# A change to a kernel

A Trainium2 kernel in raw Bass. Each change is traced through the code before it is run; then its result is given, and at the end why.

## The inputs

From the reference program:

~~~python
D_MODEL = 1024
BATCH = 1
SEQ = 2048
DEPTH = 1
GDN_HEADS = 4
GDN_DK = 128
GDN_DV = 128
CONV_K = 4
CHUNK = 64
ATTN_HEADS = 8
ATTN_DH = 64
DILATED_PAIRS = ((128, 1), (512, 4), (2048, 16))
QBLK = 128
NUM_BUCKETS = 32
REL_MAX_DIST = 2048
N_GROUPS = 4
EXPERTS_PER_GROUP = 8
N_EXPERTS = N_GROUPS * EXPERTS_PER_GROUP
TOP_K = 2
D_EXPERT = 256
MOE_BLK = 128
EPS = 1e-6
NEG_INF = -1e30
GDN_QK_W = GDN_HEADS * GDN_DK
GDN_V_W = GDN_HEADS * GDN_DV
ATTN_W = ATTN_HEADS * ATTN_DH
MIX_W = GDN_V_W + ATTN_W
GDN_CONV_W = 2 * GDN_QK_W + GDN_V_W
IN_COLS = GDN_CONV_W + GDN_V_W + 2 * GDN_HEADS + 3 * ATTN_W
kernel_name = "hybrid_gdn_dilated_attn_hmoe_block"
_drawn_inputs = setup_inputs
def setup_inputs(seed: int = 0) -> dict:
    key = jax.random.key(seed)
    ks = jax.random.split(key, 22)
    f32 = jnp.float32
    D = D_MODEL
    def nrm(k, shape, scale):
        return jax.random.normal(k, shape, f32) * scale
    dt = jnp.exp(jax.random.uniform(ks[8], (DEPTH, GDN_HEADS), f32, math.log(1e-3), math.log(1e-1)))
    return {
        "x": nrm(ks[0], (BATCH, SEQ, D), 1.0),
        "c": nrm(ks[1], (BATCH, D), 1.0),
        "w_ada": nrm(ks[2], (DEPTH, D, 6 * D), 0.5 * D ** -0.5),
        "b_ada": nrm(ks[3], (DEPTH, 6 * D), 0.02),
        "norm_mix": 1.0 + nrm(ks[4], (DEPTH, D), 0.02),
        "w_in": nrm(ks[5], (DEPTH, D, IN_COLS), D ** -0.5),
        "w_conv": nrm(ks[6], (DEPTH, CONV_K, GDN_CONV_W), CONV_K ** -0.5),
        "a_log": jnp.log(jax.random.uniform(ks[7], (DEPTH, GDN_HEADS), f32, 1.0, 16.0)),
        "dt_bias": dt + jnp.log(-jnp.expm1(-dt)),
        "gdn_norm": 1.0 + nrm(ks[9], (DEPTH, GDN_DV), 0.02),
        "attn_norm": 1.0 + nrm(ks[10], (DEPTH, ATTN_W), 0.02),
        "w_out": nrm(ks[11], (DEPTH, MIX_W, D), MIX_W ** -0.5),
        "rel_bias": nrm(ks[12], (NUM_BUCKETS, ATTN_HEADS), 0.5),
        "norm_ffn": 1.0 + nrm(ks[13], (DEPTH, D), 0.02),
        "w_router_group": nrm(ks[14], (DEPTH, D, N_GROUPS), D ** -0.5),
        "w_router_expert": nrm(ks[15], (DEPTH, D, N_EXPERTS), D ** -0.5),
        "w_gate": nrm(ks[16], (DEPTH, N_EXPERTS, D, D_EXPERT), D ** -0.5),
        "w_up": nrm(ks[17], (DEPTH, N_EXPERTS, D, D_EXPERT), D ** -0.5),
        "w_down": nrm(ks[18], (DEPTH, N_EXPERTS, D_EXPERT, D), D_EXPERT ** -0.5),
        "norm_final": 1.0 + nrm(ks[19], (D,), 0.02),
    }
def setup_inputs(seed=0):
    import zlib
    import numpy as np
    out = dict(_drawn_inputs(seed))
    spreads = {}
    factors = {'norm_mix': 3.374,
     'gdn_norm': 4.375,
     'attn_norm': 3.958,
     'norm_ffn': 2.683,
     'norm_final': 2.801}
    for name, (base, spread) in spreads.items():
        noise = np.random.default_rng([zlib.crc32(name.encode()), seed]).standard_normal(out[name].shape)
        drawn = base * np.exp(spread * noise) if base else spread * noise
        out[name] = __import__('jax').numpy.asarray(drawn.astype(out[name].dtype))
    for name, factor in factors.items():
        out[name] = (out[name] * factor).astype(out[name].dtype)
    return out
~~~

## The kernel

This version passes the check below. Parts that the changes do not touch are left out, as marked.

~~~python
import concourse.bass as bass
from concourse import mybir
from contextlib import ExitStack, contextmanager
F32 = mybir.dt.float32
I32 = mybir.dt.int32
U32 = mybir.dt.uint32
ALU = mybir.AluOpType
ACT = mybir.ActivationFunctionType
AX = mybir.AxisListType
P = 128
T = 2048
NT = T // P
D = 1024
KD = D // P
EPS = 1e-6
# ... lines 16 to 18 left out
GW = GH * P
CONV = 4
NCONV = 3 * GH
AH = 8
DH = 64
AW = AH * DH
BR = ((1, 16), (4, 4), (16, 1))
NB = len(BR)
BIAS_W = 384
NE = 32
# ... lines 29 to 31 left out
NBLK = 2 * T // P + NE
# ... lines 33 to 44 left out
C_BLK = C_IOTA + NE
C_TOK = C_BLK + NBLK
C_END = C_TOK + NT
def bucket_constants():
# ... lines 49 to 68 left out
    one = np.zeros((NE, NB, BIAS_W), np.float32)
    off = np.full((AH, NB, BIAS_W), NEG, np.float32)
    for n, (dil, _) in enumerate(BR):
# ... lines 72 to 80 left out
class Chain:
# ... lines 82 to 88 left out
    def loop(self, times, per):
        start, self.n = self.base + self.n, 0
        with self.eng.Fori(0, times) as i:
            self.base = i * per + start
            yield i
            assert self.n == per, (self.n, per)
        self.base, self.n = start + times * per, 0
class Signal:
    def __init__(self, sem, step, credit):
        self.inc, self.step, self.credit = (sem, step), step, credit
    def n(self, n):
        return self.inc[0], n * self.step + self.credit * self.step
class Room:
# ... lines 102 to 110 left out
    def sb(self, name, shape, dt=F32):
        return self.ctx.enter_context(self.nc.sbuf_tensor(f"{self.tag}_{name}", shape, dt))
    def plain(self, name):
        self.sem_list.append(self.nc.alloc_semaphore(name=f"{self.tag}_{name}"))
        return self.sem_list[-1]
    def sig(self, name, step=1, credit=1):
        s = Signal(self.plain(name), step, credit)
        self.all.append(s)
        return s
    def sigs(self, name, n=2, step=1, credit=1):
        return [self.sig(f"{name}{k}", step, credit) for k in range(n)]
# ... lines 122 to 127 left out
def one_tile(ap, i):
    return ap[:, bass.ds(i, 1), :].rearrange("p a n -> p (a n)")
def one(ap, i):
    r = ap[(bass.ds(i, 1),) + (slice(None),) * (ap.ndim - 1)]
    names = " ".join("bcde"[:ap.ndim - 2])
    return r.rearrange(f"a p {names} -> (a p) {names}")
def condition_and_project(nc, m, a):
    HALVES = 2
    KH = KD // HALVES
    NW, NX = 3, 3
# ... lines 138 to 143 left out
    with Room(nc, "cp") as R:
# ... lines 145 to 154 left out
        junk = R.sb("junk", [P, D])
        eps = R.sb("eps", [P, 1])
        ss = R.sb("ss", [P, NX])
        ps = m.ps
        S = R.sigs
        c_in, cst_in, wt_in, nrm_in = R.sig("c_in", 16), R.sig("cst_in", 16), R.sig("wt_in", 16), R.sig("nrm_in", 16)
        w_in, bb_in, x_in = S("w_in", NW, 16), S("bb_in", 2, 16), S("x_in", NX, 16)
        z_out, v_out = S("z_out", 2, 16), S("v_out", 2, 16)
        eps_set, w_used, acc_ready, sum_done, mod_ready, gain_ready = (R.sig(n) for n in ("eps_set", "w_used", "acc_ready", "sum_done", "mod_ready", "gain_ready"))
        std_ready, xg_ready, h_ready, tr_done, ht_ready = (R.sig(n) for n in ("std_ready", "xg_ready", "h_ready", "tr_done", "ht_ready"))
        a_done, b_done, c_done, za_ready, zb_ready, vb_ready, vc_ready, ba_ready = (R.sig(n) for n in ("a_done", "b_done", "c_done", "za_ready", "zb_ready", "vb_ready", "vc_ready", "ba_ready"))
        dve_self, act_self = R.plain("dve_self"), R.plain("act_self")
        gain, shift, gain2 = m.mod[:, D:2 * D], m.mod[:, 0:D], m.mod[:, 4 * D:5 * D]
        with R.block() as block:
# ... lines 169 to 285 left out
            def _(dve):
                link = Chain(dve, dve_self)
                V = nc.vector
                def weigh(n):
                    blk, half = n // HALVES, n % HALVES
                    to = acc[:, blk % 2, :]
# ... lines 292 to 294 left out
                    for k in range(KH):
                        by = ct[:, half * KH + k:half * KH + k + 1]
# ... lines 297 to 352 left out
def project_channels(nc, m, a):
# ... lines 354 to 356 left out
    HIST = CONV - 1
    AHEAD = (NCONV + 1) * GROUPS
    with Room(nc, "pc") as R:
# ... lines 360 to 372 left out
        junk = R.sb("junk", [P, 2, GW])
# ... lines 374 to 378 left out
        ps = m.ps
        ROWS, KKQ, KT, VT, NTB = 2, 3, 5, 6, 7
        SUM, LAST = 5, 6
        S = R.sigs
        small_in, zeroed = R.sig("small_in", 16), R.sig("zeroed")
        y_ready, sp_ready, g_ready, sums_done, diff_ready, eg_ready, nbe_ready = (R.sig(n) for n in ("y_ready", "sp_ready", "g_ready", "sums_done", "diff_ready", "eg_ready", "nbe_ready"))
# ... lines 385 to 395 left out
        last = ps[:, LAST, 0:NT * GH]
# ... lines 397 to 411 left out
        with R.block() as block:
# ... lines 413 to 504 left out
            def _(pool):
                def decays(c):
                    b = c % 2
                    if c >= 2:
                        pool.wait_ge(*rows_done.n(c - 1))
                    nc.gpsimd.tensor_tensor(h4(gu[:, b, :]), c4(C_UI), m.g[:, c, :].unsqueeze(2).to_broadcast([P, GH, P]), ALU.mult).then_inc(*gu_ready.inc)
                def decayed_q(c):
                    b = c % 2
                    pool.wait_ge(*qkv_in[b].n(c // 2 + 1))
                    pool.wait_ge(*erow_ready.n(c + 1))
                    nc.gpsimd.tensor_tensor(qg[:, b, :], qg[:, b, :], qkv[:, b, 0:GH, :].rearrange("p h n -> p (h n)"), ALU.mult).then_inc(*qg_ready.inc)
                pool.wait_ge(*g_ready.n(1))
                decays(0)
                for c in range(NT):
                    if c + 1 < NT:
                        decays(c + 1)
                    decayed_q(c)
            @block.tensor
            def _(pe):
# ... lines 524 to 531 left out
                def sums():
# ... lines 533 to 536 left out
                def rows(c):
# ... lines 538 to 584 left out
            def _(act):
                link = Chain(act, act_self)
                def take_group(n):
                    ch, g = n // GROUPS, n % GROUPS
                    b = ch % 2
                    if ch < NCONV:
                        to = pre[:, b, HIST:]
                        if g == 0 and ch >= 2:
                            act.wait_ge(*cv_ready.n(ch - 1))
                    else:
                        to = cv[:, b, :]
# ... lines 596 to 652 left out
            def _(dve):
# ... lines 654 to 722 left out
                def solve(columns):
                    for j in columns:
                        rest, row = SB - 1 - j, j + 1
                        to = tmp[:, 0:rest * row].rearrange("p (i j) -> p i j", j=row)
# ... lines 727 to 753 left out
def deltanet(nc, m, a):
    with Room(nc, "gd") as R:
# ... lines 756 to 764 left out
        gain = R.sb("gain", [P, P])
        eps = R.sb("eps", [P, 1])
        ps = m.ps
        Y, ZZ, ZT, KS, U, DS, O = 0, 1, 2, 3, 4, 5, 6
        S = R.sigs
        gain_in, later_in, zeroed, eps_set = R.sig("gain_in", 16), R.sig("later_in", 16), R.sig("zeroed"), R.sig("eps_set")
# ... lines 771 to 773 left out
        o_done, o_ready, osq_ready, std_ready, rstd_ready, y_out_ready = (R.sig(n) for n in ("o_done", "o_ready", "osq_ready", "std_ready", "rstd_ready", "y_out_ready"))
# ... lines 775 to 787 left out
        with R.block() as block:
# ... lines 789 to 850 left out
            def _(pool):
# ... lines 852 to 862 left out
                for c in range(NT):
# ... lines 864 to 871 left out
                    nc.gpsimd.tensor_tensor(h4(o[:, b, :]), h4(o[:, b, :]), st[:, b, :].unsqueeze(2).to_broadcast([P, GH, P]), ALU.mult).then_inc(*y_out_ready.inc)
            @block.tensor
            def _(pe):
# ... lines 875 to 909 left out
                def outputs(c):
# ... lines 911 to 917 left out
                    if c >= 2:
                        pe.wait_ge(*o_ready.n(c - 1))
# ... lines 920 to 938 left out
            def _(act):
                act.wait_ge(*eps_set.n(1))
                nc.scalar.activation(nrm[:, :, :], m.ssq[:, :, :], ACT.Sqrt, bias=eps[:, :]).then_inc(*nstd_ready.inc)
                act.wait_ge(*nrm_ready.n(2))
                for c in range(NT):
# ... lines 944 to 956 left out
                    nc.scalar.copy(o[:, b, :], ps[:, O + b, :]).then_inc(*o_ready.inc)
                    act.wait_ge(*osq_ready.n(c + 1))
                    nc.scalar.activation(st[:, b, :], st[:, b, :], ACT.Sqrt, bias=eps[:, :], scale=1.0 / P).then_inc(*std_ready.inc)
            @block.vector
            def _(dve):
                nc.vector.memset(eps[:, :], EPS).then_inc(*eps_set.inc)
# ... lines 963 to 965 left out
                nc.vector.reciprocal(nrm[:, :, :], nrm[:, :, :]).then_inc(*nrm_ready.inc)
                dve.wait_ge(*nrm_ready.n(1))
                nc.vector.tensor_scalar(nrm[:, :, 0:GH], nrm[:, :, 0:GH], float(P) ** -0.5, None, ALU.mult).then_inc(*nrm_ready.inc)
# ... lines 969 to 1021 left out
def bias_tables(nc, m, a):
    with Room(nc, "bt") as R:
# ... lines 1024 to 1026 left out
        rows = R.sb("rows", [AH, NB * BIAS_W])
# ... lines 1028 to 1030 left out
        ps = m.ps
        with R.block() as block:
            @block.sync
            def _(sp):
                sp.dma_start(rel[:, :], a["rel_bias"]).then_inc(*small_in.inc)
                sp.dma_start(hot[:, :], a["bucket_one"]).then_inc(*small_in.inc)
                sp.dma_start(off[:, :], a["bucket_off"]).then_inc(*small_in.inc)
                sp.wait_ge(*rows_ready.n(NB))
                sp.dma_start(m.bias_d, rows[:, :]).then_inc(*rows_out.inc)
                sp.wait_ge(*rows_out.n(1))
                for n in range(NB):
                    src = bass.AP(m.bias_d.tensor, n * BIAS_W, [[1, P], [NB * BIAS_W, AH], [1, 2 * P]])
                    sp.dma_start(flip[:, n, :, :], src).then_inc(*flip_in.inc)
            @block.tensor
            def _(pe):
                pe.wait_ge(*small_in.n(3))
                for n in range(NB):
                    nc.tensor.matmul(ps[0:AH, n, 0:BIAS_W], rel[:, :], hot[:, n * BIAS_W:(n + 1) * BIAS_W], start=True, stop=True).then_inc(*rows_done.inc)
                pe.wait_ge(*flip_in.n(NB))
                for n in range(NB):
                    pe.wait_ge(*read.n(n))
                    for h in range(0, AH, 2):
                        last = nc.tensor.matmul(ps[:, 4 + h // 2, :], m.cst[:, C_FLIP:C_FLIP + P], flip[:, n, h:h + 2, :].rearrange("p h k -> p (h k)"), start=True, stop=True)
                    last.then_inc(*done.inc)
            @block.vector
            def _(dve):
                for n in range(NB):
                    dve.wait_ge(*rows_done.n(n + 1))
                    s = slice(n * BIAS_W, (n + 1) * BIAS_W)
                    nc.vector.tensor_tensor(rows[:, s], ps[0:AH, n, 0:BIAS_W], off[:, s], ALU.add).then_inc(*rows_ready.inc)
                for n in range(NB):
                    dve.wait_ge(*done.n(n + 1))
                    nc.vector.tensor_copy(m.bias[:, n, :, :].rearrange("p h k -> p (h k)"), ps[:, 4:8, :].rearrange("p b n -> p (b n)")).then_inc(*read.inc)
def attention(nc, m, a):
# ... lines 1065 to 1075 left out
        for run in RUNS:
# ... lines 1077 to 1089 left out
        (u0, _, _, types, _), i, j = unit
# ... lines 1091 to 1094 left out
        (_, branch, _, _, first), i, j = unit
        return branch, BR[branch][0], first(i, j)
    with Room(nc, "at") as R:
# ... lines 1098 to 1105 left out
        ps = m.ps
        later_in = R.sig("later_in", 16)
        v_in, out = R.sigs("v_in", 2, 16), R.sigs("out", 2, 16)
        q_ready, k_ready, o_ready = R.sigs("q_ready"), R.sigs("k_ready"), R.sigs("o_ready")
        s_done, s_read, max_ready, p_ready = R.sigs("s_done", credit=3), R.sigs("s_read"), R.sigs("max_ready"), R.sigs("p_ready")
        pt_done, pt_ready, pv_done = R.sigs("pt_done", credit=2), R.sigs("pt_ready"), R.sigs("pv_done", credit=3)
        with R.block() as block:
            @block.sync
            def _(sp):
                for unit, prev in units(sp):
# ... lines 1116 to 1125 left out
                    if prev:
# ... lines 1127 to 1129 left out
                        sp.wait_ge(*o_ready[b].n(n + 1))
# ... lines 1131 to 1135 left out
            def _(pool):
                for unit, prev in units(pool):
                    if unit:
                        b, n, n2 = numbers(unit)
                        lo = first_key(unit)
                        branch, dil, first = place(unit)
                        pool.wait_ge(*s_done[1].n(n2 - 2))
                        nc.gpsimd.tensor_copy(qb[:, b, :, :], qk[:, 0:STEPS, bass.DynSlice(first, P, step=dil)]).then_inc(*q_ready[b].inc)
                        nc.gpsimd.tensor_copy(kb[:, b, :, lo:], qk[:, STEPS:, bass.DynSlice(first - (P - lo) * dil, 2 * P - lo, step=dil)]).then_inc(*k_ready[b].inc)
            @block.tensor
            def _(pe):
# ... lines 1147 to 1166 left out
                def sums(unit, s):
                    b, n, n2 = numbers(unit)
                    e, c = s % 2, n2 + s // 2
                    if s == 0:
                        pe.wait_ge(*v_in[b].n(n + 1))
                        pe.wait_ge(*o_ready[b].n(n))
# ... lines 1173 to 1193 left out
            def _(dve):
                for unit, prev in units(dve):
                    if unit:
                        b, n, n2 = numbers(unit)
                        lo = first_key(unit)
                        for s in range(STEPS):
                            e, c = s % 2, n2 + s // 2
                            dve.wait_ge(*s_done[e].n(c + 1))
                            dve.wait_ge(*pt_done[e].n(c - 1))
                            nc.vector.scalar_tensor_tensor(p[:, s, :, lo:], ps[:, 2 * e:2 * e + 2, lo:2 * P], DH ** -0.5, m.bias[:, unit[0][1], 2 * s:2 * s + 2, lo:], ALU.mult, ALU.add).then_inc(*s_read[e].inc)
                            dve.wait_ge(*s_read[e].n(c + 1))
                            nc.vector.tensor_reduce(low[:, b, 2 * s:2 * s + 2], p[:, s, :, lo:], AX.X, ALU.max, negate=True).then_inc(*max_ready[e].inc)
                    if prev:
                        b, n, n2 = numbers(prev)
                        dve.wait_ge(*pv_done[1].n(n2 + 2))
                        dve.wait_ge(*p_ready[1].n(n2 + 2))
                        dve.wait_ge(*out[b].n(n))
                        nc.vector.tensor_copy(o[:, b, AW:], low[:, b, :])
                        nc.vector.tensor_copy(o[:, b, 0:AW], ps[:, 6 + b, :]).then_inc(*o_ready[b].inc)
# ... lines 1213 to 1238 left out
def after(b, q):
    return 1 - b, q + b
def before(b, q):
    return 1 - b, q - 1 + b
# ... lines 1243 to 1250 left out
def mix_out(nc, m, a):
    OW = AW + 2 * AH
    with Room(nc, "mo") as R:
        w = m.w_out
        wr = R.sb("wr", [P, KD, NG + NE])
        gain = R.sb("gain", [P, AW])
        eps = R.sb("eps", [P, 1])
# ... lines 1258 to 1264 left out
        ss = R.sb("ss", [P, 2, 2])
        yt = R.sb("yt", [P, 2, KD, P])
        h = R.sb("h", [P, 2, D])
        ht = R.sb("ht", [P, 2, KD, P])
        junk = R.sb("junk", [P, D])
        ps = m.ps
        S = R.sigs
        w_in, eps_set = R.sig("w_in", 16), R.sig("eps_set")
        tile_in, x_in = S("tile_in", 2, 16), S("x_in", 2, 16)
# ... lines 1274 to 1280 stand in the diff
        dve_self, act_self = R.plain("dve_self"), R.plain("act_self")
        gate, gain2, shift2 = m.mod[:, 2 * D:3 * D], m.mod[:, 4 * D:5 * D], m.mod[:, 3 * D:4 * D]
        with R.block() as block:
            @block.sync
            def _(sp):
                sp.dma_start(gain[:, :], row_bc(a["attn_norm"], AW)).then_inc(*w_in.inc)
                sp.dma_start(wr[:, :, :], a["w_router"]).then_inc(*w_in.inc)
                def load_y(t, b, q):
                    sp.wait_ge(*yt_done[b].n(q))
                    sp.dma_start(y[:, b, 0:GW], one(m.y_d, t)).then_inc(*tile_in[b].inc)
                    src = m.o_d[:, bass.ds(t, 1), :, :].rearrange("n a p w -> p (n a) w")
                    sp.dma_start(o[:, b, :, :], src).then_inc(*tile_in[b].inc)
                def load_x(t, b, q):
                    sp.wait_ge(*x2_ready[b].n(q))
                    sp.dma_start(x[:, b, :], one(a["x"], t)).then_inc(*x_in[b].inc)
                load_y(0, 0, 0)
                load_y(1, 1, 0)
                with sp.Fori(0, NT // 2 - 1) as i:
                    for b in range(2):
                        load_x(2 * i + b, b, i)
                        load_y(2 * i + (2 + b), b, i + 1)
                for b in range(2):
                    load_x(NT - 2 + b, b, NT // 2 - 1)
            @block.tensor
            def _(pe):
# ... lines 1306 to 1309 left out
                def turn_y(b, q):
                    pe.wait_ge(*y_ready[b].n(q + 1))
                    b1, q1 = before(b, q)
                    pe.wait_ge(*yt_ready[b1].n(q1 + 1))
                    transposes(y[:, b, :], 0, yt_done[b])
                def turn_h(b, q):
                    pe.wait_ge(*h_ready[b].n(q + 1))
                    b1, q1 = before(b, q)
                    pe.wait_ge(*lg_ready[b1].n(q1 + 1))
                    transposes(h[:, b, :], 6, ht_done[b])
                def logits(b, q):
                    pe.wait_ge(*ht_ready[b].n(q + 1))
# ... lines 1322 to 1343 left out
            def _(dve):
                link = Chain(dve, dve_self)
                nc.vector.memset(eps[:, :], EPS).then_inc(*eps_set.inc)
                dve.wait_ge(*w_in.n(2))
                def put_together(b, q):
# ... lines 1349 to 1352 left out
                    nc.vector.tensor_tensor(wt[:, b, :, :], lo[:, b, :].unsqueeze(1).to_broadcast([P, NB, AH]), low, ALU.subtract).then_inc(*diff_ready[b].inc)
# ... lines 1354 to 1363 left out
                    nc.vector.tensor_tensor(o[:, b, 0, 0:AW], o[:, b, 0, 0:AW], o[:, b, 2, 0:AW], ALU.add).then_inc(*sum_ready[b].inc)
                    dve.wait_ge(*sq_ready[b].n(q + 1))
                    link(nc.vector.reciprocal(ss[:, b, 0:1], ss[:, b, 0:1]))
                    nc.vector.scalar_tensor_tensor(y[:, b, GW:2 * GW], o[:, b, 0, 0:AW], ss[:, b, 0:1], gain[:, :], ALU.mult, ALU.mult).then_inc(*y_ready[b].inc)
                def residual(b, q):
                    dve.wait_ge(*w_done[b].n(q + 1))
                    link(nc.vector.tensor_tensor(x2(b, q), ps[:, 2 + 2 * b:4 + 2 * b, :].rearrange("p n w -> p (n w)"), gate, ALU.mult))
                    dve.wait_ge(*x_in[b].n(q + 1))
                    nc.vector.tensor_tensor(x2(b, q), x2(b, q), x[:, b, :], ALU.add).then_inc(*x2_ready[b].inc)
                    dve.wait_ge(*xsq_ready[b].n(q + 1))
                    link(nc.vector.reciprocal(ss[:, b, 1:2], ss[:, b, 1:2]))
                    dve.wait_ge(*h_out[b].n(q))
                    dve.wait_ge(*ht_done[b].n(q))
# ... lines 1377 to 1393 left out
            def _(act):
                link = Chain(act, act_self)
                act.wait_ge(*eps_set.n(1))
                act.wait_ge(*w_in.n(2))
                def put_together(b, q):
                    act.wait_ge(*diff_ready[b].n(q + 1))
                    nc.scalar.activation(wt[:, b, :, :], wt[:, b, :, :], ACT.Exp).then_inc(*exp_ready[b].inc)
                    act.wait_ge(*sum_ready[b].n(q + 1))
                    link(nc.scalar.activation(junk[:, 0:AW], o[:, b, 0, 0:AW], ACT.Square, accum_out=ss[:, b, 0:1]))
                    nc.scalar.activation(ss[:, b, 0:1], ss[:, b, 0:1], ACT.Sqrt, bias=eps[:, :], scale=1.0 / AW).then_inc(*sq_ready[b].inc)
# ... lines 1404 to 1407 left out
                def take_ht(b, q):
                    act.wait_ge(*ht_done[b].n(q + 1))
                    act.wait_ge(*lg_done[b].n(q))
                    nc.scalar.copy(ht[:, b, :, :].rearrange("p k n -> p (k n)"), ps[:, 6:8, :].rearrange("p k n -> p (k n)")).then_inc(*ht_ready[b].inc)
                def take_logits(t, b, q):
                    act.wait_ge(*lg_done[b].n(q + 1))
                    nc.scalar.copy(m.lg[:, bass.ds(t * (NG + NE), NG + NE)], ps[:, 6, 0:NG + NE]).then_inc(*lg_ready[b].inc)
                def residual(t, b, q):
# ... lines 1416 to 1421 stand in the diff
                take_yt(0, 0)
                put_together(1, 0)
                for t, b, q in steps(lambda times: link.loop(times, 4)):
                    early = is_tile(t, 0) or is_tile(t, 1)
                    late = is_tile(t, NT - 2) or is_tile(t, NT - 1)
                    if not is_tile(t, NT - 1):
                        take_yt(*after(b, q))
# ... lines 1429 to 1438 left out
                take_logits(NT - 2, 0, q)
                residual(NT - 1, 1, q)
                take_ht(1, q)
# ... lines 1442 to 1447 stand in the diff
    BIG = 64.0
    with Room(nc, "ro") as R:
        gm = R.sb("gm", [P, NT])
# ... lines 1451 to 1457 left out
        idx = R.sb("idx", [P, NT])
# ... lines 1459 to 1468 left out
        cmp = R.sb("cmp", [P, NBLK, NE])
        some = R.sb("some", [P, NE])
        rank = R.sb("rank", [P, NE])
        first = R.sb("first", [P, NE + 1])
        none = R.sb("none", [P, NE])
        started = R.sb("started", [P, NBLK])
# ... lines 1475 to 1482 stand in the diff
        both_ready, ranks_done, zero_set, zero_out, pos_ready = R.sig("both_ready"), R.sig("ranks_done"), R.sig("zero_set"), R.sig("zero_out", 16), R.sig("pos_ready")
        tok_out, tok_in = R.plain("tok_out"), R.sig("tok_in", 16)
        tok_all = R.sig("tok_all")
        lg = m.lg[:, :].rearrange("p (t n) -> p t n", n=LW)
        gl = lg[:, :, 0:NG]
        def over(ap, n):
            return ap.unsqueeze(2).to_broadcast([P, ap.shape[1], n])
        def iota(n):
            return m.cst[:, C_IOTA:C_IOTA + n].unsqueeze(1).to_broadcast([P, NT, n])
        with R.block() as block:
# ... lines 1493 to 1501 stand in the diff
                link = Chain(dve, dve_self)
                V = nc.vector
                def first_of(one_hot, values, top, n):
                    link(V.tensor_tensor(one_hot, values, over(top, n), ALU.is_equal))
                    link(V.tensor_scalar(one_hot, one_hot, -BIG, BIG, ALU.mult, ALU.add))
# ... lines 1507 to 1514 stand in the diff
                dve.wait_ge(*gexp_ready.n(1))
                link(V.tensor_reduce(gs[:, :], eg[:, :, :], AX.X, ALU.add))
                link(V.tensor_scalar(gone[:, :, :], gone[:, :, :], -NEG, NEG, ALU.mult, ALU.add))
                for g in range(NG):
                    ins = V.tensor_tensor(el[:, :, g * EG:(g + 1) * EG], lg[:, :, NG + g * EG:NG + (g + 1) * EG], gone[:, :, g:g + 1].to_broadcast([P, NT, EG]), ALU.add)
# ... lines 1520 to 1542 left out
                link(V.tensor_tensor(el[:, :, :], el[:, :, :], pad[:, :].unsqueeze(1).to_broadcast([P, NT, NE]), ALU.add))
                for n in range(2):
                    link(V.tensor_tensor(t1[:, :, :], el[:, :, :], hot[:, n, :, :], ALU.mult))
                    link(V.tensor_reduce(destf[:, n, :], t1[:, :, :], AX.X, ALU.add))
                link(V.tensor_copy(m.dest[:, :, :], destf[:, :, :]))
                link(V.tensor_scalar(part[:, :, :], m.dest[:, :, :], 7, None, ALU.arith_shift_right))
# ... lines 1549 to 1555 stand in the diff
                link(V.tensor_tensor(rank[:, :], rank[:, :], some[:, :], ALU.mult))
                iota_n = m.cst[:, C_IOTA:C_IOTA + NE].unsqueeze(2).to_broadcast([P, NE, NE])
                link(V.tensor_scalar(rank[:, :], rank[:, :], -1.0, None, ALU.add))
                link(V.tensor_tensor(sq[:, :, :], iota_n, rank[:, :].unsqueeze(1).to_broadcast([P, NE, NE]), ALU.is_equal))
                link(V.tensor_tensor(sq2[:, :, :], sq[:, :, :], m.cst[:, C_IOTA:C_IOTA + NE].unsqueeze(1).to_broadcast([P, NE, NE]), ALU.mult))
# ... lines 1561 to 1585 left out
            def _(act):
                act.wait_ge(*gsub_ready.n(1))
                nc.scalar.activation(eg[:, :, :], eg[:, :, :], ACT.Exp).then_inc(*gexp_ready.inc)
                act.wait_ge(*esub_ready.n(1))
                nc.scalar.activation(e2[:, :], e2[:, :], ACT.Exp).then_inc(*eexp_ready.inc)
            @block.tensor
            def _(pe):
                pe.wait_ge(*both_ready.n(1))
                rows = both[:, :, :].rearrange("p t e -> p (t e)")
                nc.tensor.matmul(ps[:, 0, :], m.cst[:, C_US:C_US + P], rows, start=True, stop=True)
                nc.tensor.matmul(ps[:, 1, :], m.ones, rows, start=True, stop=True).then_inc(*ranks_done.inc)
            @block.gpsimd
# ... lines 1598 to 1613 stand in the diff
        wd = R.sb("wd", [P, 2 * (DE // P) * D])
        sg = R.sb("sg", [P, 2, DE])
        hid = R.sb("hid", [P, 2, DE])
        hidt = R.sb("hidt", [P, 2, DE // P, P])
        y = R.sb("y", [P, 2, D])
        zero = R.sb("zero", [P, D])
# ... lines 1620 to 1631 stand in the diff
            pairs = eng.value_load(m.pairs[0:1, 0:1], min_val=1, max_val=NBLK // 2 - 1)
            yield 0, 0, 0, True, False
            with eng.Fori(0, NBLK // 2 - 1) as i:
                with eng.If(i < pairs):
                    yield i * 2 + 1, 1, i, False, False
                    yield i * 2 + 2, 0, i + 1, False, False
            yield pairs * 2 + 1, 1, pairs, False, True
# ... lines 1639 to 1644 stand in the diff
                        free = sp.value_load(m.by_expert[0:1, 1, bass.ds(2 * i + b, 1)], min_val=0, max_val=NBLK)
                        sp.wait_ge(*gu_done.n(free))
                        sp.dma_start(wgu[:, b * WGU:(b + 1) * WGU].rearrange("p (k n) -> p k n", k=KD), one(a["w_gate_up"], e)).then_inc(*wgu_in[b].inc)
                        sp.wait_ge(*y_done.n(free))
                        sp.dma_start(wd[:, b * WD:(b + 1) * WD].rearrange("p (k n) -> p k n", k=DE // P), one(a["w_down"], e)).then_inc(*wd_in[b].inc)
# ... lines 1650 to 1674 stand in the diff
                    pe.wait_ge(xg_in[b], q * 16 + 16)
                    b1, q1 = before(b, q)
                    pe.wait_ge(*xt_ready[b1].n(q1 + 1))
# ... lines 1678 to 1693 left out
                def down(b, q, loads, half):
                    wait_for(wd_in, loads)
                    pe.wait_ge(*ht_ready[b].n(q + 1))
                    b1, q1 = before(b, q)
                    pe.wait_ge(*y_ready[b1].n(q1 + 1))
# ... lines 1699 to 1704 left out
                for t, b, q, head, tail in blocks(pe):
# ... lines 1706 to 1713 left out
                    b1, q1 = before(b, q)
                    pe.wait_ge(*ht_ready[b1].n(q1 + 1))
                    for k in range(DE // P):
                        last = nc.tensor.transpose(ps[:, 4, k * P:(k + 1) * P], hid[:, b, k * P:(k + 1) * P], m.ident)
                    last.then_inc(*ht_done[b].inc)
                    if not tail:
                        gate_up(*after(b, q), *next_weights)
                down(1, q, *weights_of(t))
            @block.scalar
            def _(act):
                def take_x(t, b, q):
                    act.wait_ge(*xt_done[b].n(q + 1))
# ... lines 1726 to 1734 stand in the diff
                    act.wait_ge(*hid_ready[b].n(q))
                    nc.scalar.activation(sg[:, b, :], ps[:, 2 + b, 0:DE], ACT.Silu).then_inc(*sg_ready[b].inc)
                    if not tail:
                        take_x(t + 1, *after(b, q))
                    act.wait_ge(*ht_done[b].n(q + 1))
                    if not is_tile(t, 0) and not is_tile(t, 1):
# ... lines 1741 to 1760 stand in the diff
                    dve.wait_ge(*gu_done.n(t + 1))
                    dve.wait_ge(*sg_ready[b].n(q + 1))
                    dve.wait_ge(*ht_done[b].n(q))
                    nc.vector.tensor_tensor(hid[:, b, :], sg[:, b, :], ps[:, 2 + b, DE:], ALU.mult).then_inc(*hid_ready[b].inc)
                    if not tail:
                        dve.wait_ge(xg_in[b], q * 16 + 16)
                        take_idx(t + 2, b)
                    if not head:
                        take_y(t - 1, *before(b, q))
                take_y(t, 1, q)
# ... lines 1771 to 1849 stand in the diff
    with nc.sbuf_tensor("bias", [P, NB, AH, 2 * P], F32) as m.bias:
        bias_tables(nc, m, a)
        attention(nc, m, a)
PHASES = (condition_and_project, project_channels, deltanet, attention_part, mix_out, route, experts, finish)
def block_kernel(nc, a, out):
# ... lines 1855 to 1857 left out
    with ExitStack() as ctx:
        def sb(name, shape, dt=F32):
            return ctx.enter_context(nc.sbuf_tensor(name, shape, dt))
        def dram(name, shape, dt=F32):
            return nc.dram_tensor(name, shape, dt, kind="Internal").ap()
        m.cst = sb("cst", [P, C_END])
# ... lines 1864 to 1871 left out
        m.gate = sb("gate", [P, 2, NT])
        m.dest = sb("dest", [P, 2, NT], I32)
# ... lines 1874 to 1880 stand in the diff
        m.v_d = dram("v_d", [NT, P, AW])
# ... lines 1882 to 1890 stand in the diff
        m.nb_d, m.xb_d, m.xtb_d = dram("nb_d", [NT * GH * P // SB, SB * SB]), dram("xb_d", [NT * GH * P // SB, SB * SB]), dram("xtb_d", [NT * GH * P // SB, SB * SB])
        big = sb("big", [P, NT * D])
        m.ht = big[:, :].rearrange("p (k n) -> p k n", k=KD)
        m.qk = big[:, :].rearrange("p (c n) -> p c n", n=T)
        m.x2 = big[:, :].rearrange("p (t n) -> p t n", n=D)
# ... lines 1896 to 1902 left out
def kernel(**inputs):
# ... lines 1904 to 1914 left out
    cst, bucket_one, bucket_off = bucket_constants()
# ... lines 1916 to 1939 left out
~~~

## The check

Each version is built for the chip and then run in the instruction-level simulator with its race detector on. The run must end, and the outputs must be finite and agree with the reference within bounds. A version can fail by a data race, a semaphore race, a deadlock, NaN or inf, wrong values, a read of memory that it has not written, or a refusal by the build. The simulator fills memory that was never written with NaN and refuses most reads of bytes that still belong to an earlier tile.

## Change 1, to the kernel above

~~~diff
--- before.py
+++ after.py
@@ -1274,7 +1274,7 @@
         diff_ready, exp_ready, sum_ready, sq_ready, y_ready = S("diff_ready"), S("exp_ready"), S("sum_ready"), S("sq_ready"), S("y_ready")
         yt_done, yt_ready, w_done = S("yt_done"), S("yt_ready"), S("w_done")
         x2_ready, xsq_ready, h_ready = S("x2_ready"), S("xsq_ready"), S("h_ready")
-        h_out = S("h_out", 2, 16)
+        h_out, x2_out = S("h_out", 2, 16), R.sig("x2_out", 16)
         def x2(b, q):
             return one_tile(m.x2, 2 * q + b)
         ht_done, ht_ready, lg_done, lg_ready = S("ht_done"), S("ht_ready"), S("lg_done"), S("lg_ready")
@@ -1416,6 +1416,7 @@
                     act.wait_ge(*x2_ready[b].n(q + 1))
                     link(nc.scalar.activation(junk[:, :], x2(b, q), ACT.Square, accum_out=ss[:, b, 1:2]))
                     nc.scalar.activation(ss[:, b, 1:2], ss[:, b, 1:2], ACT.Sqrt, bias=eps[:, :], scale=1.0 / D).then_inc(*xsq_ready[b].inc)
+                    act.dma_start(one(m.acc_d, t), x2(b, q)).then_inc(*x2_out.inc)
                     act.wait_ge(*h_ready[b].n(q + 1))
                     act.dma_start(one(m.h_d, t), h[:, b, :]).then_inc(*h_out[b].inc)
                 put_together(0, 0)
@@ -1442,6 +1443,7 @@
                 take_logits(NT - 1, 1, q)
                 for b in range(2):
                     act.wait_ge(*h_out[b].n(NT // 2))
+                    act.wait_ge(*x2_out.n(NT))
                     act.wait_ge(*lg_ready[b].n(NT // 2))
 def route(nc, m, a):
     LW = NG + NE
@@ -1475,8 +1477,8 @@
         starti = R.sb("starti", [P, NBLK], I32)
         sq = R.sb("sq", [P, NE, NE])
         sq2 = R.sb("sq2", [P, NE, NE])
-        toki = R.sb("toki", [P, NT], I32)
-        zero = R.sb("zero", [P, NBLK], I32)
+        toki = R.sb("toki", [P, 2, NT, 2], I32)
+        blank = R.sb("blank", [P, NBLK, 2], I32)
         ps = m.ps
         dve_self = R.plain("dve_self")
         gsub_ready, gexp_ready, esub_ready, eexp_ready = R.sig("gsub_ready"), R.sig("gexp_ready"), R.sig("esub_ready"), R.sig("eexp_ready")
@@ -1493,9 +1495,9 @@
             @block.sync
             def _(sp):
                 sp.wait_ge(*zero_set.n(1))
-                sp.dma_start(m.slot_tok_d, zero[:, :]).then_inc(*zero_out.inc)
+                sp.dma_start(m.slot_tok_d, blank[:, :, :]).then_inc(*zero_out.inc)
                 sp.wait_ge(*tok_all.n(1))
-                sp.dma_start(m.slot_tok[:, 0:NBLK], m.slot_tok_d).then_inc(*tok_in.inc)
+                sp.dma_start(m.slot_tok[:, 0:NBLK, :], m.slot_tok_d).then_inc(*tok_in.inc)
                 sp.wait_ge(*tok_in.n(1))
             @block.vector
             def _(dve):
@@ -1507,8 +1509,10 @@
                     link(V.tensor_tensor(one_hot, one_hot, iota(n), ALU.add))
                     link(V.tensor_reduce(idx[:, :], one_hot, AX.X, ALU.min))
                     link(V.tensor_tensor(one_hot, iota(n), over(idx[:, :], n), ALU.is_equal))
-                V.memset(zero[:, :], 0).then_inc(*zero_set.inc)
-                link(V.memset(m.slot_tok[:, NBLK:NBLK + 1], 0))
+                link(V.tensor_scalar(blank[:, :, 0], m.cst[:, C_TOK:C_TOK + 1].to_broadcast([P, NBLK]), float(T), None, ALU.add))
+                V.memset(blank[:, :, 1], 0).then_inc(*zero_set.inc)
+                dve.wait_ge(*zero_set.n(1))
+                link(V.tensor_copy(m.slot_tok[:, NBLK, :], blank[:, 0, :]))
                 link(V.tensor_reduce(gm[:, :], gl, AX.X, ALU.max))
                 V.tensor_tensor(eg[:, :, :], gl, over(gm[:, :], NG), ALU.subtract).then_inc(*gsub_ready.inc)
                 first_of(gone[:, :, :], gl, gm[:, :], NG)
@@ -1549,7 +1553,9 @@
                 link(V.tensor_scalar(pos[:, :, :], m.dest[:, :, :], P - 1, None, ALU.bitwise_and))
                 link(V.tensor_copy(destf[:, :, :], part[:, :, :]))
                 link(V.scalar_tensor_tensor(destf[:, :, :], pos[:, :, :], float(NBLK), destf[:, :, :], ALU.mult, ALU.add))
-                link(V.tensor_copy(toki[:, :], m.cst[:, C_TOK:C_TOK + NT]))
+                for n in range(2):
+                    link(V.tensor_copy(toki[:, n, :, 0], m.cst[:, C_TOK:C_TOK + NT]))
+                    link(V.tensor_copy(toki[:, n, :, 1].bitcast(F32), m.gate[:, n, :]))
                 V.tensor_copy(pos[:, :, :], destf[:, :, :]).then_inc(*pos_ready.inc)
                 link(V.tensor_tensor(some[:, :], ends[:, :], pad[:, :], ALU.is_gt))
                 link(V.tensor_tensor_scan(rank[:, :], m.ones[:, 0:NE], some[:, :], 0.0, ALU.mult, ALU.add))
@@ -1598,16 +1604,17 @@
             def _(pool):
                 pool.wait_ge(*pos_ready.n(1))
                 pool.wait_ge(*zero_out.n(1))
-                flat = m.slot_tok_d.rearrange("p b -> (p b)").unsqueeze(1)
+                flat = m.slot_tok_d.rearrange("p b x -> (p b) x")
                 for t in range(NT):
                     for n in range(2):
                         pool.indirect_dma_start(out=flat, out_offset=bass.IndirectOffsetOnAxis(ap=pos[:, n, t:t + 1].bitcast(U32), axis=0),
-                                                in_=toki[:, t:t + 1], in_offset=None).then_inc(tok_out, 16)
+                                                in_=toki[:, n, t, :], in_offset=None).then_inc(tok_out, 16)
                 pool.wait_ge(tok_out, 2 * NT * 16)
                 pool.sem_inc(*tok_all.inc)
 def experts(nc, m, a):
     with Room(nc, "ex") as R:
-        idx = R.sb("idx", [P, 2], I32)
+        idx, to = R.sb("idx", [P, 2], I32), R.sb("to", [P, 2], I32)
+        by = R.sb("by", [P, 2])
         xg = R.sb("xg", [P, 2, D])
         xt = R.sb("xt", [P, 2, KD, P])
         wgu = R.sb("wgu", [P, 2 * KD * 2 * DE])
@@ -1620,12 +1627,12 @@
         ps = m.ps
         S = R.sigs
         idx_ready, xg_in, seen = S("idx_ready"), [R.plain("xg_in0"), R.plain("xg_in1")], R.plain("seen")
-        zero_set, zero_out, seen_sp = R.sig("zero_set"), R.sig("zero_out", 16), R.plain("seen_sp")
-        seen_act = R.plain("seen_act")
+        zero_set, zero_out = R.sig("zero_set"), R.sig("zero_out", 16)
         wgu_in, wd_in = S("wgu_in", 2, 16), S("wd_in", 2, 16)
         gu_done, y_done = R.sig("gu_done"), R.sig("y_done")
         xt_done, xt_ready, sg_ready, hid_ready = S("xt_done"), S("xt_ready"), S("sg_ready"), S("hid_ready")
-        ht_done, ht_ready, y_ready, out = S("ht_done"), S("ht_ready"), S("y_ready"), S("out", 2, 16)
+        ht_done, ht_ready, y_ready, out = S("ht_done"), S("ht_ready"), S("y_ready"), [R.plain("out0"), R.plain("out1")]
+        added = R.sig("added", credit=2)
         gate = m.mod[:, 5 * D:6 * D]
         WGU, WD = KD * 2 * DE, DE // P * D
         def blocks(eng):
@@ -1639,6 +1646,9 @@
         with R.block() as block:
             @block.sync
             def _(sp):
+                sp.wait_ge(*zero_set.n(1))
+                sp.dma_start(m.h_d[NT], zero[:, :]).then_inc(*zero_out.inc)
+                sp.dma_start(m.acc_d[NT], zero[:, :]).then_inc(*zero_out.inc)
                 with sp.Fori(0, NE // 2) as i:
                     for b in range(2):
                         e = sp.value_load(m.by_expert[0:1, 0, bass.ds(2 * i + b, 1)], min_val=0, max_val=NE - 1)
@@ -1650,25 +1660,32 @@
                 for b in range(2):
                     sp.wait_ge(*wgu_in[b].n(NE // 2))
                     sp.wait_ge(*wd_in[b].n(NE // 2))
-                pairs = sp.value_load(m.pairs[0:1, 0:1], min_val=1, max_val=NBLK // 2 - 1)
-                sp.wait_ge(*zero_set.n(1))
-                with sp.Fori(0, NBLK // 2 - 1) as i:
-                    with sp.If(pairs <= i):
-                        for b in range(2):
-                            sp.dma_start(one(m.ys_d, 2 * i + (2 + b)), zero[:, :]).then_inc(*zero_out.inc)
-                unused = sp.value_load(m.pairs[0:1, 1:2], min_val=0, max_val=NBLK // 2 - 1)
-                sp.wait_ge(*zero_out.n(unused * 2))
-                sp.sem_inc(seen_sp, 1)
             @block.gpsimd
             def _(pool):
                 rows = m.h_d.rearrange("t p n -> (t p) n")
-                for t, b, q, head, tail in blocks(pool):
+                sums = m.acc_d.rearrange("t p n -> (t p) n")
+                def gather(b, q):
                     pool.wait_ge(*xt_done[b].n(q))
                     pool.sem_inc(seen, 1)
                     pool.wait_ge(*idx_ready[b].n(q + 1))
                     pool.sem_inc(seen, 1)
                     pool.indirect_dma_start(out=xg[:, b, :], out_offset=None, in_=rows,
                                             in_offset=bass.IndirectOffsetOnAxis(ap=idx[:, b:b + 1].bitcast(U32), axis=0)).then_inc(xg_in[b], 16)
+                def add_y(s, b, q):
+                    pool.wait_ge(*y_ready[b].n(q + 1))
+                    pool.sem_inc(seen, 1)
+                    pool.wait_ge(*added.n(s - 1))
+                    pool.sem_inc(seen, 1)
+                    pool.indirect_dma_start(out=sums, out_offset=bass.IndirectOffsetOnAxis(ap=to[:, b:b + 1].bitcast(U32), axis=0),
+                                            in_=y[:, b, :], in_offset=None, compute_op=ALU.add).then_inc(out[b], 16)
+                pool.wait_ge(*zero_out.n(2))
+                gather(0, 0)
+                for t, b, q, head, tail in blocks(pool):
+                    if not tail:
+                        gather(*after(b, q))
+                    if not head:
+                        add_y(t - 1, *before(b, q))
+                add_y(t, 1, q)
             @block.tensor
             def _(pe):
                 def turn_x(b, q):
@@ -1726,9 +1743,6 @@
                     if not is_tile(t, 0) and not is_tile(t, 1):
                         act.wait_ge(*gu_done.n(t - 1))
                     nc.scalar.copy(xt[:, b, :, :].rearrange("p k n -> p (k n)"), ps[:, 0:2, :].rearrange("p k n -> p (k n)")).then_inc(*xt_ready[b].inc)
-                def store_y(t, b, q):
-                    act.wait_ge(*y_ready[b].n(q + 1))
-                    act.dma_start(one(m.ys_d, t), y[:, b, :]).then_inc(*out[b].inc)
                 take_x(0, 0, 0)
                 for t, b, q, head, tail in blocks(act):
                     act.wait_ge(*gu_done.n(t + 1))
@@ -1741,20 +1755,21 @@
                         act.wait_ge(*y_done.n(t - 1))
                     nc.scalar.copy(hidt[:, b, :, :].rearrange("p k n -> p (k n)"), ps[:, 4, 0:DE]).then_inc(*ht_ready[b].inc)
                     if not head:
-                        store_y(t - 1, *before(b, q))
-                store_y(t, 1, q)
-                for b in range(2):
-                    act.wait_ge(*out[b].n(q + 1))
-                    act.sem_inc(seen_act, 1)
+                        b1, q1 = before(b, q)
+                        act.wait_ge(out[b1], q1 * 16 + 16)
+                        act.sem_inc(*added.inc)
+                act.wait_ge(out[1], q * 16 + 16)
+                act.sem_inc(*added.inc)
             @block.vector
             def _(dve):
                 nc.vector.memset(zero[:, :], 0.0).then_inc(*zero_set.inc)
                 def take_y(t, b, q):
                     dve.wait_ge(*y_done.n(t + 1))
-                    dve.wait_ge(*out[b].n(q))
-                    nc.vector.tensor_tensor(y[:, b, :], ps[:, 6:8, :].rearrange("p n w -> p (n w)"), gate, ALU.mult).then_inc(*y_ready[b].inc)
+                    dve.wait_ge(*added.n(t - 2))
+                    nc.vector.tensor_copy(to[:, b:b + 1], m.slot_tok[:, bass.ds(t, 1), 0])
+                    nc.vector.scalar_tensor_tensor(y[:, b, :], ps[:, 6:8, :].rearrange("p n w -> p (n w)"), m.slot_tok[:, bass.ds(t, 1), 1].bitcast(F32), gate, ALU.mult, ALU.mult).then_inc(*y_ready[b].inc)
                 def take_idx(t, b):
-                    nc.vector.tensor_copy(idx[:, b:b + 1], m.slot_tok[:, bass.ds(t, 1)]).then_inc(*idx_ready[b].inc)
+                    nc.vector.tensor_copy(idx[:, b:b + 1], m.slot_tok[:, bass.ds(t, 1), 0]).then_inc(*idx_ready[b].inc)
                 take_idx(0, 0)
                 take_idx(1, 1)
                 for t, b, q, head, tail in blocks(dve):
@@ -1771,79 +1786,56 @@
 def finish(nc, m, a):
     NBUF = 4
     with Room(nc, "fi") as R:
-        idx = R.sb("idx", [P, NBUF, 2], I32)
-        yg = R.sb("yg", [P, NBUF, 2, D])
+        x = R.sb("x", [P, NBUF, D])
         gain = R.sb("gain", [P, D])
         o = R.sb("o", [P, NBUF, D])
         junk = R.sb("junk", [P, D])
-        ss = R.sb("ss", [P, NBUF])
+        ss = R.sb("ss", [P, NT])
         eps = R.sb("eps", [P, 1])
-        def S(name, step=1):
-            return R.sigs(name, NBUF, step)
         gain_in, eps_set = R.sig("gain_in", 16), R.sig("eps_set")
-        yg_in, seen = [R.plain(f"yg_in{b}") for b in range(NBUF)], R.plain("seen")
-        idx_ready, scaled, sum_ready, sq_ready, o_ready, out = S("idx_ready"), S("scaled"), S("sum_ready"), S("sq_ready"), S("o_ready"), S("out", 16)
+        x_in, out = R.sigs("x_in", NBUF, 16), R.sigs("out", NBUF, 16)
+        sq_ready, o_ready = R.sig("sq_ready"), R.sig("o_ready")
         dve_self, act_self = R.plain("dve_self"), R.plain("act_self")
-        N = NT // NBUF
         with R.block() as block:
             @block.sync
             def _(sp):
+                def load(t):
+                    if t >= NBUF:
+                        sp.wait_ge(*o_ready.n(t - NBUF + 1))
+                    sp.dma_start(x[:, t % NBUF, :], m.acc_d[t]).then_inc(*x_in[t % NBUF].inc)
+                load(0)
+                load(1)
                 sp.dma_start(gain[:, :], row_bc(a["norm_final"], D)).then_inc(*gain_in.inc)
-            @block.gpsimd
-            def _(pool):
-                rows = m.ys_d.rearrange("t p n -> (t p) n")
-                with pool.Fori(0, N) as i:
-                    for b in range(NBUF):
-                        pool.wait_ge(*sum_ready[b].n(i))
-                        pool.sem_inc(seen, 1)
-                        pool.wait_ge(*idx_ready[b].n(i + 1))
-                        pool.sem_inc(seen, 1)
-                        for n in range(2):
-                            pool.indirect_dma_start(out=yg[:, b, n, :], out_offset=None, in_=rows,
-                                                    in_offset=bass.IndirectOffsetOnAxis(ap=idx[:, b, n:n + 1].bitcast(U32), axis=0)).then_inc(yg_in[b], 16)
+                for t in range(2, NBUF):
+                    load(t)
+                for t in range(NT):
+                    sp.wait_ge(*o_ready.n(t + 1))
+                    sp.dma_start(m.out[t], o[:, t % NBUF, :]).then_inc(*out[t % NBUF].inc)
+                    if t + NBUF < NT:
+                        load(t + NBUF)
+                for b in range(NBUF):
+                    sp.wait_ge(*out[b].n(NT // NBUF))
             @block.scalar
             def _(act):
                 link = Chain(act, act_self)
                 act.wait_ge(*eps_set.n(1))
-                with link.loop(N, NBUF) as i:
-                    for b in range(NBUF):
-                        act.wait_ge(yg_in[b], i * 32 + 32)
-                        nc.scalar.activation(yg[:, b, 0, :], yg[:, b, 0, :], ACT.Copy, scale=m.gate[:, 0, bass.ds(NBUF * i + b, 1)]).then_inc(*scaled[b].inc)
-                    for b in range(NBUF):
-                        act.wait_ge(*sum_ready[b].n(i + 1))
-                        link(nc.scalar.activation(junk[:, :], o[:, b, :], ACT.Square, accum_out=ss[:, b:b + 1]))
-                        nc.scalar.activation(ss[:, b:b + 1], ss[:, b:b + 1], ACT.Sqrt, bias=eps[:, :], scale=1.0 / D).then_inc(*sq_ready[b].inc)
-                    for b in range(NBUF):
-                        act.wait_ge(*o_ready[b].n(i + 1))
-                        act.dma_start(one(m.out, NBUF * i + b), o[:, b, :]).then_inc(*out[b].inc)
-                for b in range(NBUF):
-                    act.wait_ge(*out[b].n(N))
+                for t in range(NT):
+                    b = t % NBUF
+                    act.wait_ge(*x_in[b].n(t // NBUF + 1))
+                    link(nc.scalar.activation(junk[:, :], x[:, b, :], ACT.Square, accum_out=ss[:, t:t + 1]))
+                    nc.scalar.activation(ss[:, t:t + 1], ss[:, t:t + 1], ACT.Sqrt, bias=eps[:, :], scale=1.0 / D).then_inc(*sq_ready.inc)
             @block.vector
             def _(dve):
                 link = Chain(dve, dve_self)
-                V = nc.vector
-                V.memset(eps[:, :], EPS).then_inc(*eps_set.inc)
+                nc.vector.memset(eps[:, :], EPS).then_inc(*eps_set.inc)
                 dve.wait_ge(*gain_in.n(1))
-                def take_idx(t, b):
-                    V.tensor_copy(idx[:, b, :], m.dest[:, :, bass.ds(t, 1)].rearrange("p n a -> p (n a)")).then_inc(*idx_ready[b].inc)
-                def tiles(i, ahead):
-                    for b in range(NBUF):
-                        dve.wait_ge(*scaled[b].n(i + 1))
-                        dve.wait_ge(yg_in[b], i * 32 + 32)
-                        if ahead:
-                            take_idx(NBUF * i + NBUF + b, b)
-                        dve.wait_ge(*out[b].n(i))
-                        link(V.scalar_tensor_tensor(o[:, b, :], yg[:, b, 1, :], m.gate[:, 1, bass.ds(NBUF * i + b, 1)], yg[:, b, 0, :], ALU.mult, ALU.add))
-                        V.tensor_tensor(o[:, b, :], o[:, b, :], one_tile(m.x2, NBUF * i + b), ALU.add).then_inc(*sum_ready[b].inc)
-                    for b in range(NBUF):
-                        dve.wait_ge(*sq_ready[b].n(i + 1))
-                        link(V.reciprocal(ss[:, b:b + 1], ss[:, b:b + 1]))
-                        V.scalar_tensor_tensor(o[:, b, :], o[:, b, :], ss[:, b:b + 1], gain[:, :], ALU.mult, ALU.mult).then_inc(*o_ready[b].inc)
-                for b in range(NBUF):
-                    take_idx(b, b)
-                with link.loop(N - 1, 2 * NBUF) as i:
-                    tiles(i, True)
-                tiles(N - 1, False)
+                for t in range(NT):
+                    b = t % NBUF
+                    dve.wait_ge(*sq_ready.n(t + 1))
+                    link(nc.vector.reciprocal(ss[:, t:t + 1], ss[:, t:t + 1]))
+                    dve.wait_ge(*x_in[b].n(t // NBUF + 1))
+                    dve.wait_ge(*out[b].n(t // NBUF))
+                    nc.vector.scalar_tensor_tensor(o[:, b, :], x[:, b, :], ss[:, t:t + 1], gain[:, :], ALU.mult, ALU.mult).then_inc(*o_ready.inc)
 class Shared:
     pass
 def attention_part(nc, m, a):
@@ -1874,7 +1866,7 @@
         m.by_expert = sb("by_expert", [P, 2, NE], I32)
         m.by_block = sb("by_block", [P, 3, NBLK], I32)
         m.pairs = sb("pairs", [P, 2], I32)
-        m.slot_tok = sb("slot_tok", [P, NBLK + 1], I32)
+        m.slot_tok = sb("slot_tok", [P, NBLK + 1, 2], I32)
         m.ps = ctx.enter_context(nc.psum_tensor("ps", [P, 8, BANK], F32))
         m.ident, m.ones = m.cst[:, C_ID:C_ID + P], m.cst[:, C_ONE:C_ONE + P]
         m.z_d = dram("z_d", [NT, P, GW])
@@ -1882,9 +1874,8 @@
         m.y_d = dram("y_d", [NT, P, GW])
         m.bias_d = dram("bias_d", [AH, NB * BIAS_W])
         m.o_d = dram("o_d", [NB, NT, P, AW + 2 * AH])
-        m.h_d = dram("h_d", [NT, P, D])
-        m.slot_tok_d = dram("slot_tok_d", [P, NBLK], I32)
-        m.ys_d = dram("ys_d", [NBLK, P, D])
+        m.h_d, m.acc_d = dram("h_d", [NT + 1, P, D]), dram("acc_d", [NT + 1, P, D])
+        m.slot_tok_d = dram("slot_tok_d", [P, NBLK, 2], I32)
         m.ch_d = dram("ch_d", [m.NCH, P, T])
         m.nt_d, m.aqk_d = dram("nt_d", [NT, P, GW]), dram("aqk_d", [NT, P, GW])
         m.kg_d, m.vb_d, m.qg_d = dram("kg_d", [NT, P, GW]), dram("vb_d", [NT, P, GW]), dram("qg_d", [NT, P, GW])
~~~

### Trace

1. Hunks in order.
   - `mix_out`: new signal `x2_out`, one store of x2 to `acc_d` per tile, wait for NT.
   - `route`: `toki` becomes [P,2,NT,2], `blank` replaces `zero`, slots carry token and gate bits, scatter rows are two words.
   - `experts`: `to`, `by`; `out` plain, `added` credit 2; zeroing of row block NT; pool `gather`/`add_y`; ACT counts `added`; DVE gates y.
   - `finish`: reads `acc_d` instead of gathering.
   - Memory: `slot_tok` [P,NBLK+1,2]; `h_d`, `acc_d` NT+1; `ys_d` gone.

2. Does the store of x2 read finished data? ACT passes `x2_ready[b].n(q + 1)` before it. Each tile has its own part of `big`, so no later tile overwrites it. All 16 stores share one semaphore, but the only wait is `x2_out.n(NT)`, the full count. `acc_d[0..15]` is complete before the block ends.

3. `blank[:, :, 0]` is C_TOK column 0 plus 2048, taken as partition number p plus 2048: rows 2048..2175. `h_d` and `acc_d` have 17*128 = 2176 rows, so the last index is in bounds. The memset of `blank[:, :, 1]` follows the linked write and raises `zero_set`; SP waits for that, and DVE waits again before copying column NBLK. With NBLK = 64, the highest `take_idx(t + 2)` at pairs = 31 is column 64, which exists.

4. Scatter: `flat` is (p b) x, row p*64+blk, two contiguous words, source `toki[:, n, t, :]` [P,2]. The 32 scatters are unordered with each other but hit distinct slots. `toki` is linked before `pos_ready`. Is `m.gate` written before `toki` reads it? The lines that write it are left out; nothing printed contradicts it, and no verdict rests on that.

5. Zero rows. SP waits for `zero_set`, writes `h_d[NT]` and `acc_d[NT]`; pool waits `zero_out.n(2)` before gather 0 and before any add. Padding gathers therefore read zeros, and the gate word is 0, so their contribution is a finite zero.

6. Gather order. Pool issues gather 0, then in block 0 gather 1, in block t gather t+1. gather(t+1) needs `xt_done` of t-1 and `idx_ready` of t+1, which DVE raises in block t-1 after `xg_in`. In the tail no gather is issued. No cycle appears in the printed lines: add t-1 needs y of t-1, whose `down` needs `ht_ready` from ACT block t-1, before ACT waits for add t-1 in block t.

7. Meaning of `added`. `n(n)` returns n + 2. Other signals, such as `s_done` with credit 3 whose wait starts at `n(-2)` = 1 and whose `n(c + 1)` must mean c+1 completions, show that the semaphore starts at its credit. So `added.n(k)` means k increments. ACT in block t waits `out` of t-1 and increments: after block 1 the count is 1 (add 0 landed), after block 2 it is 2.

8. Is y[b] reused safely? `take_y(s)` waits `added.n(s - 2)`, so only adds 0..s-3 are shown done, while y[s%2] was read by add s-2. For s = 2 the threshold is 2, already true at start. Another path: ACT block s-1 ends with the wait on `out` of s-2; only after that does it copy `hidt` for s and raise `ht_ready`. `down(s)` waits for `ht_ready`, `y_done` follows, and `take_y(s)` waits `y_done.n(t + 1)`. So for s = 2 add 0 has landed. The same path protects `to[:, b]`. The weak wait is covered here.

9. Are two adds ordered with each other? `add_y(s)` waits `y_ready` of s and `added.n(s - 1)`.
   - s = 0: threshold 1, start value 2, passes.
   - s = 1: threshold 2, start value 2, passes with add 0 never waited for.
   - s = 2: threshold 3, needs one increment, add 0; add 1 may be in flight.
   - middle s = 10: nine increments, adds 0..8; add 9 is open.
   - tail s = 2*pairs+1: adds up to s-2; add s-1 is open.

10. Does the path of step 8 close this too? It gives add s-2 before `y_ready` of s. For add s-1, the ACT wait stands in block s after the `hidt` copy for s, so `down(s)`, `take_y(s)` and `y_ready` can all occur without it. `pe.wait_ge(*y_ready[b1].n(q1 + 1))` shows that y of s-1 was computed, not added. Pool's `sem_inc(seen, 1)` has no printed waiter. Nothing orders add s-1 before add s.

11. Do neighbouring adds share bytes? A token has two experts, which can sit in neighbouring blocks. More surely, padding slots take row 2048+p by partition: if two neighbouring blocks each have an empty partition 127, both add to row 2175. 4096 assignments over 32 experts average 128 per expert in blocks of 128, so part-filled neighbours are practically certain. Unused blocks beyond the count, run because of pairing, are all padding too.

12. Does the shared Pool queue help? The Trainium skill's DMA page says that an accumulating DMA reads its destination and writes it later with nothing holding the bytes, that the same ring does not protect against another accumulate, and that the earlier semaphore must be waited for. The scatters in `route` differ, since their slots are distinct.

13. Remaining new code. `scalar_tensor_tensor` has one PSUM tensor, a [P,1] SBUF scalar in fp32 bits, and SBUF `gate`: legal. Accumulate is issued from Pool, as that same page requires. `by` is unused.

14. `finish`: the last adds are covered, add 2*pairs by the tail block's `out[b1]`, add 2*pairs+1 by `out[1]`. load(4) waits `o_ready.n(1)`, after DVE and, through `sq_ready`, ACT have read x[0]. o[b] waits `out[b].n(t // NBUF)`. `ss` has a column per tile. Load 15 and store 15 are waited for in turn.

15. Weighing: no hang, bounds fault or illegal operand is visible. The fault is the accumulate of block s against that of block s-1 on `acc_d`, first possible at s = 1. Lost additions on token rows would be a consequence, but the simulator may well apply the adds in order, and the detector would report the unordered access first. The doubt is whether it tracks indirect accumulates on one queue as unordered. The forecast is a data race on `acc_d`.

Verdict before the run: it fails with a data race (chance of passing: 30 in 100).

### Result

The version failed with a data race.

~~~text
RaceCondition: Single-core race (core 0)
READ(acc_d) without proper synchronization with prior op WRITE(acc_d) that updates ex_out0 to 400, but this READ only waited on ex_out0 >= 384 since its last clear or decrement (91 increments before that are not counted). Both are SDMA packets (numbered per (queue, engine) ring, over the whole run, in the order their producers registered them): prior is packet #130 on SWDGE queue 0 (qPoolDynamic) engine 2; current is packet #131 on SWDGE queue 0 (qPoolDynamic) engine 2: same ring (engine 2), but no packet from #130 up to (not including) #131 carries DMB, and a bit on the later packet itself or [cut]
Prior Instruction I-11718 :  PL DMACopy out=[dt.float32@acc_d_set:[[1024, 2176], [1, 1024]]] in=[dt.float32@ex_y_set:[[2048, 128], [1, 1024]], dt.uint32@ex_to_set:[[2, 128], [1, 1]], R[Pool_last_index_11716]] queue=qPoolDynamic mode=Copy oob_is_err=True cce_op=AluOpType.add single_packet=False ant_dge_precooked=False  update:S[ex_out0]+=16
Current Instruction I-11727 :  PL DMACopy out=[dt.float32@acc_d_set:[[1024, 2176], [1, 1024]]] in=[dt.float32@ex_y_set+1024:[[2048, 128], [1, 1024]], dt.uint32@ex_to_set+1:[[2, 128], [1, 1]], R[Pool_last_index_11725]] queue=qPoolDynamic mode=Copy oob_is_err=True cce_op=AluOpType.add single_packet=False ant_dge_precooked=False  update:S[ex_out1]+=16
~~~

## Trying a fix

Step 9's off-by-one, at `s` = 49: `ex_out0` 400 is add 48's completion, while `added.n(s - 1)` covers adds 0 to 47 and so only `ex_out0 >= 384`. `added.n(s)` supplies add 48. The message is cut after the DMB remark. Step 8 shows that `take_y` is covered.

~~~diff
--- before.py
+++ after.py
@@ -1675,5 +1675,5 @@
                     pool.wait_ge(*y_ready[b].n(q + 1))
                     pool.sem_inc(seen, 1)
-                    pool.wait_ge(*added.n(s - 1))
+                    pool.wait_ge(*added.n(s))
                     pool.sem_inc(seen, 1)
                     pool.indirect_dma_start(out=sums, out_offset=bass.IndirectOffsetOnAxis(ap=to[:, b:b + 1].bitcast(U32), axis=0),
~~~

With `added.n(s)`, add `s` is issued only after ACT has seen adds 0 to `s - 1` land. ACT raises count `s` in block `s`, needing only add `s - 1`, which Pool issues earlier; the tail's increment serves the last `add_y`. So no cycle arises, and add 0 passes on the credit. The risk is a fault in `finish` or in values that the race hid, which the printed lines do not suggest. Chance of passing: 85 in 100.

The patched version passed the check.

The run confirms that ordering the final add behind its predecessor is enough for the check; the patched version was not run on a chip. The patch cures the fault. Inside the loop `added.n(s)` adds no new order, because add s-1 has already landed by then. It gives up only the overlap of the last two adds. `added.n(t - 2)` in `take_y` is equally weak, though covered; `added.n(t - 1)` would state the order there.

## Why change 1 failed

The last accumulate into `acc_d` starts before the previous one is known to have landed.

Inside the loop another chain supplies the order that the short wait does not. `take_y(s)` runs in DVE block s+1 behind `sg_ready`. ACT issues that Silu after its block s, where it waited for `out` of s-1. The final `take_y(t, 1, q)` has no following block, so nothing covers its predecessor: the reported pair is the last one.

Before the change each block was stored to its own rows of `ys_d`, so no order was needed.

The rule is on the Trainium skill's DMA page: the same ring does not order two accumulates, and the earlier semaphore must be waited for. A chip can lose an addition where both blocks name one token row. Whether blocks 48 and 49 do is not printed. Lost zeros in padding rows are harmless.

The trace in hindsight. The forecast was right. Step 9, on its tail line, found the short wait: "add s-1 is open". Its line for s = 0 is also true. Three lines are false as orderings: "add 0 never waited for" (s = 1), "add 1 may be in flight" (s = 2) and "add 9 is open" (s = 10); `sg_ready` of block s+1 closes each.

Step 10 is false for every s from 1 to `2*pairs`, though true for the last add, where it says that `take_y(s)` and `y_ready` "can all occur without it", and "Nothing orders add s-1 before add s". Step 15 is false: "first possible at s = 1"; it is the final pair, here 48 and 49.

The result settles the doubt whether same-queue accumulates count as unordered. Step 11's "practically certain" is a guess. Steps 4 and 6 rested partly on left-out lines.

To carry over. When accumulating DMAs that may touch the same bytes replace separate stores, check that each add is issued only after the full completion of every earlier one on those bytes, for example by its own wait or by a chain through other engines. Follow the engine chains for the add issued after the loop separately, since the next trip's waits do not cover it.
